# A change to a kernel

A Trainium2 kernel in Tile. Each change is traced through the code before it is run; then its result is given, and at the end why.

## The inputs

From the reference program:

~~~python
D_MODEL = 1024
BATCH = 1
SEQ = 1024
DEPTH = 1
N_MIXERS = 2
EPS = 1e-6
GDN_QK_HEADS = 8
GDN_V_HEADS = 16
GDN_HEAD_DIM = 128
GDN_CONV = 4
GDN_CHUNK = 64
GDN_QK_W = GDN_QK_HEADS * GDN_HEAD_DIM
GDN_V_W = GDN_V_HEADS * GDN_HEAD_DIM
GDN_CONV_W = 2 * GDN_QK_W + GDN_V_W
GDN_IN = GDN_CONV_W + GDN_V_W + 2 * GDN_V_HEADS
NSA_HEADS = 16
NSA_GROUPS = 4
NSA_HPG = NSA_HEADS // NSA_GROUPS
NSA_HEAD_DIM = 64
NSA_CMP_LEN = 32
NSA_CMP_STRIDE = 16
NSA_SLC_LEN = 64
NSA_TOP_K = 8
NSA_WINDOW = 512
NSA_QBLOCK = 128
NSA_Q_W = NSA_HEADS * NSA_HEAD_DIM
NSA_KV_W = NSA_GROUPS * NSA_HEAD_DIM
NSA_IN = 2 * NSA_Q_W + 6 * NSA_KV_W + 3 * NSA_HEADS
REL_BUCKETS = 32
REL_MAX_DIST = 128
NEG_INF = -1e30
kernel_name = 'hybrid_gdn_nsa_adaln'
_drawn_inputs = setup_inputs
def setup_inputs(seed: int = 0) -> dict:
    key = jax.random.key(seed)
    ks = jax.random.split(key, 20)
    n_a = (DEPTH + N_MIXERS - 1) // N_MIXERS
    n_b = DEPTH // N_MIXERS
    nrm = lambda k, shape, scale: jax.random.normal(k, shape, jnp.float32) * scale
    dt = jnp.exp(jax.random.uniform(ks[7], (n_a, GDN_V_HEADS), jnp.float32, math.log(1e-3), math.log(1e-1)))
    return {
        'x': nrm(ks[0], (BATCH, SEQ, D_MODEL), 1.0),
        'c': nrm(ks[1], (BATCH, D_MODEL), 1.0),
        'ada_w': nrm(ks[2], (DEPTH, D_MODEL, 3 * D_MODEL), D_MODEL ** -0.5),
        'ada_b': nrm(ks[3], (DEPTH, 3 * D_MODEL), 0.01),
        'norm_g': 1.0 + nrm(ks[4], (DEPTH, D_MODEL), 0.05),
        'gdn_w_in': nrm(ks[5], (n_a, D_MODEL, GDN_IN), D_MODEL ** -0.5),
        'gdn_conv_w': nrm(ks[6], (n_a, GDN_CONV, GDN_CONV_W), GDN_CONV ** -0.5),
        'gdn_a_log': jnp.log(jax.random.uniform(ks[8], (n_a, GDN_V_HEADS), jnp.float32, 1.0, 16.0)),
        'gdn_dt_bias': dt + jnp.log(-jnp.expm1(-dt)),
        'gdn_norm_w': 1.0 + nrm(ks[9], (n_a, GDN_HEAD_DIM), 0.05),
        'gdn_w_out': nrm(ks[10], (n_a, GDN_V_W, D_MODEL), GDN_V_W ** -0.5),
        'nsa_w_in': nrm(ks[11], (n_b, D_MODEL, NSA_IN), D_MODEL ** -0.5),
        'nsa_cmp_pos': nrm(ks[12], (n_b, 2, NSA_CMP_LEN, NSA_HEAD_DIM), 0.1),
        'nsa_cmp_w1': nrm(ks[13], (n_b, 2, NSA_CMP_LEN * NSA_HEAD_DIM, NSA_HEAD_DIM), (NSA_CMP_LEN * NSA_HEAD_DIM) ** -0.5),
        'nsa_cmp_w2': nrm(ks[14], (n_b, 2, NSA_HEAD_DIM, NSA_HEAD_DIM), NSA_HEAD_DIM ** -0.5),
        'nsa_w_out': nrm(ks[15], (n_b, NSA_Q_W, D_MODEL), NSA_Q_W ** -0.5),
        'rel_bias': nrm(ks[16], (REL_BUCKETS, NSA_HEADS), 0.5),
        'final_g': 1.0 + nrm(ks[17], (D_MODEL,), 0.05),
    }
def setup_inputs(seed=0):
    import zlib
    import numpy as np
    out = dict(_drawn_inputs(seed))
    spreads = {}
    factors = {'ada_b': 5.087}
    for name, (base, spread) in spreads.items():
        noise = np.random.default_rng([zlib.crc32(name.encode()), seed]).standard_normal(out[name].shape)
        drawn = base * np.exp(spread * noise) if base else spread * noise
        out[name] = jnp.asarray(drawn.astype(out[name].dtype))
    for name, factor in factors.items():
        out[name] = (out[name] * factor).astype(out[name].dtype)
    return out
~~~

## The kernel

This version passes the check below. Parts that the changes do not touch are left out, as marked.

~~~python
import itertools
from contextlib import ExitStack
import concourse.bass as bass
import concourse.tile as tile
from concourse import mybir
from concourse._compat import with_exitstack
from concourse.masks import make_identity
F32 = mybir.dt.float32
F32R = mybir.dt.float32r
BF16 = mybir.dt.bfloat16
AF = mybir.ActivationFunctionType
ALU = mybir.AluOpType
PSUM = bass.MemoryType.PSUM
DRAM = bass.MemoryType.DRAM
P = 128
EPS = 1e-6
NEG = -1e30
LAG = 4
NLAST = 3
START = 20000
D_R, D_V, D_S = 500, 600, 700
ON_PE = ()
EV_ACT = (0, 1, 3, 5, 7)
XB, WB = 8, 3
MM_HALF = 3 * 8
MM = 216
@with_exitstack
def gdn_layer(ctx: ExitStack, tc: tile.TileContext, x, c, ada_w, ada_b, norm_g, w_in, conv_w, a_log, dt_bias,
              norm_w, w_out, final_g, out):
    nc = tc.nc
    B, T, D = x.shape
    KT = D // P
    NT = T // P
    HQ = 8
    HV = 16
    NTAP = conv_w.shape[1]
    TH = 512
    NHALF = T // TH
    NCT = 32
# ... lines 40 to 43 left out
    dram = ctx.enter_context(tc.tile_pool(name="dram", bufs=1, space=DRAM))
    const = ctx.enter_context(tc.tile_pool(name="const", bufs=1))
    wpool = ctx.enter_context(tc.tile_pool(name="wpool", bufs=2))
    ident = const.tile([P, P], F32, name="ident")
    make_identity(nc, ident)
    ones = const.tile([P, P], F32, name="ones")
    nc.gpsimd.memset(ones, 1.0)
    neg_half = const.tile([P, 8], F32, name="neg_half")
    nc.gpsimd.memset(neg_half, -0.5)
    pos_half = const.tile([P, 8], F32, name="pos_half")
    nc.gpsimd.memset(pos_half, 0.5)
    eps_c = const.tile([P, 1], F32, name="eps_c")
    nc.gpsimd.memset(eps_c, EPS)
    act0 = const.tile([P, 1], F32, name="act0")
    nc.scalar.activation(act0, eps_c, AF.Silu)
    triu = const.tile([P, P], F32, name="triu")
    nc.gpsimd.affine_select(triu, ones, pattern=[[1, P]], compare_op=ALU.is_ge, fill=0.0, base=0,
                            channel_multiplier=-1)
    mask = const.tile([P, P], F32, name="mask")
    nc.vector.tensor_scalar(mask, triu, -1.0, -NEG, op0=ALU.add, op1=ALU.mult)
    cols = const.tile([P, 41], F32, name="cols")
    taps = const.tile([P, NTAP, NCT], F32, name="taps")
    scale_c = const.tile([P, KT], F32, name="scale_c")
    shift_c = const.tile([P, KT], F32, name="shift_c")
    normw_c = cols[:, 40:41]
    GS = [P, NT, HV]
    beta = const.tile(GS, F32, name="beta")
    ngc = const.tile(GS, F32, name="ngc")
    egc = const.tile(GS, F32, name="egc")
    negc = const.tile(GS, F32, name="negc")
    kdec = const.tile(GS, F32, name="kdec")
    gle = const.tile(GS, F32, name="gle")
    o_dram = dram.tile([HV, P, T], F32, name="o_dram")
    gc_dram = dram.tile([NT, HV, P], F32, name="gc_dram")
    gate_dram = dram.tile([KT, P], F32, name="gate_dram")
    sh = ExitStack()
    hpool = sh.enter_context(tc.tile_pool(name="hpool", bufs=1, side="right"))
    h_hi = hpool.tile([P, KT, T], F32R, name="h_hi")
    h_lo = hpool.tile([P, KT, T], F32R, name="h_lo")
    def split(raw, hi, lo):
        nc.scalar.copy(hi, raw)
        nc.gpsimd.tensor_tensor(lo, raw, hi.bitcast(F32), op=ALU.subtract)
    wv = w_in.rearrange("(k p) n -> p k n", p=P)
    def load_w(c0, m, pool, hi_tag="whi", lo_tag="wlo", bufs=2):
        hi = pool.tile([P, KT, P], F32R, name=hi_tag, tag=hi_tag, bufs=bufs)
        lo = pool.tile([P, KT, P], F32R, name=lo_tag, tag=lo_tag, bufs=bufs)
        for k4 in range(0, KT, 4):
            ks = slice(k4, k4 + 4)
            raw = wpool.tile([P, 4, P], F32, name="wraw", tag="wraw", bufs=3)
            nc.sync.dma_start(out=raw[:, :, :m], in_=wv[:, ks, c0:c0 + m])
            split(raw[:, :, :m], hi[:, ks, :m], lo[:, ks, :m])
        return hi, lo
    def project_k(w, m, half, ps, k):
        hi, lo = w
        s = slice(half * TH, (half + 1) * TH)
        nc.tensor.matmul(ps[:m], lhsT=hi[:, k, :m], rhs=h_hi[:, k, s], start=(k == 0), stop=False)
        nc.tensor.matmul(ps[:m], lhsT=hi[:, k, :m], rhs=h_lo[:, k, s], start=False, stop=False)
        nc.tensor.matmul(ps[:m], lhsT=lo[:, k, :m], rhs=h_hi[:, k, s], start=False, stop=(k == KT - 1))
    pp = ctx.enter_context(tc.tile_pool(name="pp", bufs=1, space=PSUM))
    nbuf = {"pj": 2, "tr": 2}
    banks = ["pj", "pj", "ks", "oq", "ts", "pot"]
    def bank(tag, shape=(P, TH)):
        return pp.tile(list(shape), F32, name=tag, tag=tag, bufs=nbuf.get(tag, 1))
    p0 = ExitStack()
    q0 = p0.enter_context(tc.tile_pool(name="q0", bufs=1))
    rows = q0.tile([41, P], F32, name="rows")
    nc.scalar.dma_start(out=rows[0:8], in_=c.rearrange("b (k p) -> (b k) p", p=P))
    nc.scalar.dma_start(out=rows[8:16], in_=norm_g.rearrange("b (k p) -> (b k) p", p=P))
    nc.scalar.dma_start(out=rows[16:40], in_=ada_b.rearrange("b (k p) -> (b k) p", p=P))
    nc.scalar.dma_start(out=rows[40:41], in_=norm_w)
    crow = q0.tile([P, P], F32, name="crow")
    nc.scalar.dma_start(out=crow, in_=conv_w.rearrange("j (k p) -> (j k) p", p=P))
    pt = bank("tr")
    nc.tensor.transpose(pt[:, :41], rows, ident[:41, :41])
    nc.scalar.copy(cols[:, 8:], pt[:, 8:41])
    nc.scalar.activation(cols[:, 0:8], pt[:, 0:8], AF.Silu)
    ptc = bank("tr", (P, P))
    nc.tensor.transpose(ptc, crow, ident)
    nc.scalar.copy(taps.rearrange("p j k -> p (j k)"), ptc)
    xT = q0.tile([P, KT, T], F32, name="xT")
    rstd = q0.tile([P, NT], F32, name="rstd")
    xts, diags = [], []
    av = ada_w.rearrange("(k p) (s i n) -> p k s i n", p=P, s=3, n=P)
    was, accss = {}, {}
    def x_load(t):
        xt = q0.tile([P, D], F32, name="xt", tag="xt", bufs=XB)
        nc.sync.dma_start(out=xt, in_=x[t * P:(t + 1) * P, :])
        xts.append(xt)
    def x_stat(t):
        r = rstd[:, t:t + 1]
        xn = q0.tile([P, D], BF16, name="xn", tag="xn", bufs=1)
        nc.scalar.activation(xn, xts[t], AF.Square, scale=D ** -0.5, accum_out=r)
        nc.gpsimd.tensor_tensor(r, r, eps_c, op=ALU.add)
        nc.gpsimd.tensor_tensor(r, r, neg_half[:, :1], op=ALU.pow)
        dg = q0.tile([P, P], F32, name="dg", tag="dg", bufs=4)
        nc.gpsimd.tensor_tensor(dg, ident, r.to_broadcast([P, P]), op=ALU.mult)
        diags.append(dg)
    def x_turn(t):
        for kk in range(2):
            px = bank(banks[(2 * t + kk) % 6], (P, 4, P))
            for j in range(4):
                nc.tensor.matmul(px[:, j], lhsT=xts[t][:, (4 * kk + j) * P:(4 * kk + j + 1) * P], rhs=diags[t],
                                 start=True, stop=True)
            if kk == 0 and t in EV_ACT:
                nc.scalar.copy(xT[:, 0:4, t * P:(t + 1) * P], px)
            else:
                nc.vector.tensor_copy(xT[:, 4 * kk:4 * kk + 4, t * P:(t + 1) * P], px)
    def ada_load(i):
        wa = q0.tile([P, KT, 2, P], F32, name="wa", tag="wa", bufs=WB)
        for s in range(2):
            nc.sync.dma_start(out=wa[:, :, s], in_=av[:, :, s, i])
        was[i] = wa
    def ada_slice(wa, accs, ks=range(KT)):
        for k in ks:
            if k == 0:
                nc.vector.tensor_scalar_mul(accs, wa[:, 0], cols[:, 0:1])
            else:
                nc.vector.scalar_tensor_tensor(accs, wa[:, k], cols[:, k:k + 1], accs, op0=ALU.mult, op1=ALU.add)
    def ada(i, ks=range(KT)):
        if i not in accss:
            accss[i] = q0.tile([P, 2, P], F32, name="accs", tag="accs", bufs=3)
        ada_slice(was[i], accss[i], ks)
    def modulate(i):
        pm = bank("tr")
        for s in range(2):
            if i in ON_PE:
                for k in range(KT):
                    nc.tensor.matmul(pm[:, s:s + 1], lhsT=was[i][:, k, s], rhs=cols[:, k:k + 1], start=(k == 0),
                                     stop=(k == KT - 1))
            else:
                nc.tensor.matmul(pm[:, s:s + 1], lhsT=accss[i][:, s], rhs=ones[:, 0:1], start=True, stop=True)
        nc.vector.tensor_tensor(shift_c[:, i:i + 1], pm[:, 0:1], cols[:, 16 + i:17 + i], op=ALU.add)
        nc.vector.tensor_scalar(scale_c[:, i:i + 1], pm[:, 1:2], cols[:, 24 + i:25 + i], 1.0, op0=ALU.add,
                                op1=ALU.add)
        nc.vector.tensor_tensor(scale_c[:, i:i + 1], scale_c[:, i:i + 1], cols[:, 8 + i:9 + i], op=ALU.mult)
        for hf in range(NHALF):
            s = slice(hf * TH, (hf + 1) * TH)
            nc.scalar.activation(xT[:, i, s], xT[:, i, s], AF.Identity, scale=scale_c[:, i:i + 1],
                                 bias=shift_c[:, i:i + 1])
            nc.scalar.copy(h_hi[:, i, s], xT[:, i, s])
            nc.gpsimd.tensor_tensor(h_lo[:, i, s], xT[:, i, s], h_hi[:, i, s].bitcast(F32), op=ALU.subtract)
    first = [(8 * P, P), (0, P), (BA0, 2 * HV)]
    w0, acc0 = [], []
    raw0 = []
    def first_w(j, load=False):
        c0, m = first[j]
        if load:
            raw = q0.tile([P, D], F32, name="w0raw", tag="xt", bufs=XB)[:, :KT * m].rearrange("p (k n) -> p k n", n=m)
            nc.sync.dma_start(out=raw, in_=wv[:, :, c0:c0 + m])
            raw0.append(raw)
            return
        hi, lo = [q0.tile([P, KT, m], F32R, name=f"w0{x}{j}") for x in ("hi", "lo")]
        split(raw0[j], hi, lo)
        w0.append((hi, lo))
    def first_project(i):
        if not acc0:
            acc0.extend([bank(banks[2 * j + hf]) for hf in range(NHALF)] for j in range(3))
        for hf in range(NHALF):
            for j in range(3):
                project_k(w0[j], first[j][1], hf, acc0[j][hf], i)
    with tc.manual_schedule(engines={nc.tensor.engine, nc.vector.engine, nc.scalar.engine, nc.gpsimd.engine}):
        for t in range(4):
            x_load(t)
        ada_load(0)
        for t in range(4, NT):
            x_load(t)
        first_w(0, True)
        ada_load(1)
        first_w(1, True)
        first_w(2, True)
        ada_load(2)
        for t in range(3):
            x_stat(t)
        for t in range(NT):
            x_turn(t)
            if t + 3 < NT:
                x_stat(t + 3)
            if 0 not in ON_PE and t >= 2:
                ada(0, range(2 * t - 4, min(2 * t - 2, KT)))
            if t >= 5:
                first_w(t - 5)
        modulate(0)
        if 1 not in ON_PE:
            ada(1)
        for i in range(KT):
            if i + 3 < KT:
                ada_load(i + 3)
            if i + 2 < KT and i + 2 not in ON_PE:
                ada(i + 2)
            if i + 1 < KT:
                modulate(i + 1)
            first_project(i)
    p0.close()
    cp = ctx.enter_context(tc.tile_pool(name="cp", bufs=2))
    TTs = [cp.tile([P, 4, 2, P], F32, name=f"TT{i}", bufs=1) for i in range(3)]
    for t in TTs:
        nc.gpsimd.memset(t, 0.0)
    TE = cp.tile([96, 8, 64], F32, name="TE", bufs=1)
    nc.gpsimd.memset(TE[0:64], 0.0)
    class Conv:
        def __init__(self, ct):
            self.ct, self.prev = ct, None
        def __call__(self, ps, dst, tag="xb", bufs=2):
            xb = cp.tile([P, TH + NTAP - 1], F32, name="xb", tag=tag, bufs=bufs)
# ... lines 248 to 254 left out
            for j in range(1, NTAP):
                nc.vector.scalar_tensor_tensor(dst, xb[:, j:j + TH], tp[:, j], dst, op0=ALU.mult, op1=ALU.add)
            nc.scalar.activation(dst, dst, AF.Silu)
            self.prev = xb
    def new_kq():
        return [cp.tile([P, 2, TH], F32, name="kq", tag="kq", bufs=4) for _ in range(NHALF)]
    kq0 = new_kq()
    for j, ct in ((0, 8), (1, 0)):
        cv = Conv(ct)
        for hf in range(NHALF):
            cv(acc0[j][hf], kq0[hf][:, j], tag="vtok", bufs=3)
    def project(w, m, half):
        ps = bank("pj")
        hi, lo = w
        sl = slice(half * TH, (half + 1) * TH)
        for k in range(KT):
            for n, (a, b) in enumerate(((hi, h_hi), (hi, h_lo), (lo, h_hi))):
                nc.tensor.matmul(ps[:m], lhsT=a[:, k, :m], rhs=b[:, k, sl], start=(k == 0 and n == 0),
                                 stop=(k == KT - 1 and n == 2))
                yield MM
        return ps
    def trans():
        return bank("tr", (P, 4, P))
    gt = cp.tile([P, 1024], F32, name="gt", tag="at", bufs=2)
# ... lines 279 to 284 left out
    ba = cp.tile([2 * HV, T], F32, name="ba", tag="ua", bufs=1)
    for hf in range(NHALF):
        nc.scalar.copy(ba[:, hf * TH:(hf + 1) * TH], acc0[2][hf][:2 * HV])
    pba = trans().rearrange("p a b -> p (a b)")[:, :256].rearrange("p (n c) -> p n c", c=2 * HV)
    for n in range(NT):
        nc.tensor.transpose(pba[:, n], ba[:, n * P:(n + 1) * P], ident[:2 * HV, :2 * HV])
    nc.scalar.activation(beta, pba[:, :, 0:HV], AF.Sigmoid)
    nc.vector.tensor_tensor(v3(yv), pba[:, :, HV:], dtb[:, None, :].to_broadcast(GS), op=ALU.add)
    nc.scalar.activation(u, yv, AF.Abs)
    nc.scalar.activation(u, u, AF.Exp, scale=-1.0)
# ... lines 295 to 315 left out
    nc.vector.tensor_scalar_mul(negc, egc, -1.0)
    nc.vector.tensor_tensor(kdec, v3(pgc[:, 1]), ngc, op=ALU.add)
    nc.scalar.activation(kdec, kdec, AF.Exp)
    def proj_kq(gi, kq):
        for j, ct in ((0, 8 + gi), (1, gi)):
            w = load_w(ct * P, P, wpool)
            cv = Conv(ct)
            for hf in range(NHALF):
                if j == 0:
                    kq.append(cp.tile([P, 2, TH], F32, name="kq", tag="kq", bufs=4))
                ps = yield from project(w, P, hf)
                cv(ps, kq[hf][:, j])
    class Group:
        pass
    def stage_a(gi, G):
        kq, h0 = G.kq, 2 * gi
        G.em, G.ktok, G.rinv, G.oeps, G.brk, G.bkd, G.TT = [], [], [], [], [], [], []
        ats = []
        D1 = dram.tile([16, P, 32], F32, name="D1", tag="D1", bufs=2)
        D2 = dram.tile([16, 4, 16, 2, 32], F32, name="D2", tag="D2", bufs=2)
        em = cp.tile([P, NT, 2, P], F32, name="em", tag="em", bufs=2)
# ... lines 337 to 343 left out
        for hf in range(NHALF):
            n0 = 4 * hf
            ssk = cp.tile([P, 4], F32, name="ssk", tag="ssk")
            ssq = cp.tile([P, 4], F32, name="ssq", tag="ssq")
            ktok = cp.tile([P, 4, P], F32, name="ktok", tag="ktok", bufs=4)
# ... lines 349 to 362 left out
            rinv = cp.tile([P, 4], F32, name="rinv", tag="rinv", bufs=4)
            nc.gpsimd.tensor_tensor(rinv, ssk, pos_half[:, :4], op=ALU.pow)
            nc.vector.reciprocal(ssk, ssk)
            oeps = cp.tile([P, 4], F32, name="oeps", tag="oeps", bufs=4)
            nc.vector.tensor_scalar(oeps, ssq, EPS, EPS * P, op0=ALU.add, op1=ALU.mult)
            brk = cp.tile([P, 4, 2], F32, name="brk", tag="brk", bufs=4)
            nc.vector.tensor_tensor(brk, beta[:, n0:n0 + 4, h0:h0 + 2], ssk[:, :, None].to_broadcast([P, 4, 2]),
                                    op=ALU.mult)
            bkd = cp.tile([P, 4, 2], F32, name="bkd", tag="bkd", bufs=4)
# ... lines 372 to 375 left out
        for hf in range(NHALF):
            em, brk = G.em[hf], G.brk[hf]
            at = cp.tile([P, 8, P], F32, name="at", tag="at", bufs=2)
# ... lines 379 to 392 left out
        ua = cp.tile([P, 32, 32], F32, name="ua", tag="ua", bufs=1)
# ... lines 394 to 396 left out
        tb = cp.tile([P, 16, 32], F32, name="tb", tag="tb", bufs=1)
        tm = cp.tile([P, 136], F32, name="tm", tag="tm", bufs=1)
# ... lines 399 to 402 left out
        for j in range(31):
            mm, ln = j // 2 + 1, 31 - j
            tmv = tm[:, :mm * ln].rearrange("p (m l) -> p m l", l=ln)
            nc.vector.tensor_tensor(tmv, tb[:, :mm, j:j + 1].to_broadcast([P, mm, ln]),
                                    ua[:, j:j + 1, j + 1:].to_broadcast([P, mm, ln]), op=ALU.mult)
            nc.vector.tensor_tensor(tb[:, :mm, j + 1:], tb[:, :mm, j + 1:], tmv, op=ALU.subtract)
        for p in range(2):
            nc.sync.dma_start(out=D2[:, :, :, p, :].rearrange("u b m i -> (u b) m i"), in_=tb[64 * p:64 * p + 64])
        yield 0, 40000
        for hf in range(NHALF):
            TT = TTs[(2 * gi + hf) % 3]
            G.TT.append(TT)
            at = ats[hf]
            tt = TT.rearrange("p n h c -> p (n h) c")
            us = slice(8 * hf, 8 * hf + 8)
            for b in range(4):
                bs = slice(32 * b, 32 * b + 32)
                nc.sync.dma_start(out=tt[bs, :, bs], in_=D2[us, b].rearrange("u m p i -> (m p) u i"))
            nc.vector.transpose(TE[0:32, :, 0:32], tt[0:32, :, 0:32])
            nc.vector.transpose(TE[32:64, :, 32:64], tt[32:64, :, 32:64])
            nc.vector.transpose(TE[64:96, :, 0:32], tt[64:96, :, 64:96])
            v8 = lambda t: t.rearrange("p a (b c) -> p (a b) c", c=64)
            pa = v8(trans())
            for u in range(8):
                nc.tensor.matmul(pa[32:64, u, :32], lhsT=at[0:32, u, 32:64], rhs=TE[0:32, u, 0:32], start=True,
                                 stop=True)
                nc.tensor.matmul(pa[96:128, u, :32], lhsT=at[64:96, u, 96:128], rhs=TE[64:96, u, 0:32], start=True,
                                 stop=True, tile_position=(64, 96))
            yield 400, 1000
            pn = cp.tile([P, 8, 32], F32, name="pn", tag="pn2", bufs=1)
            nc.scalar.mul(pn[32:64], pa[32:64, :, :32], -1.0)
            nc.vector.tensor_scalar_mul(pn[96:128], pa[96:128, :, :32], -1.0)
            px = v8(trans())
            for u in range(8):
                nc.tensor.matmul(px[0:32, u, :32], lhsT=pn[32:64, u], rhs=tt[32:64, u, 32:64], start=True, stop=True)
                nc.tensor.matmul(px[64:96, u, :32], lhsT=pn[96:128, u], rhs=tt[96:128, u, 96:128], start=True,
                                 stop=True, tile_position=(96, 64))
                nc.tensor.matmul(px[32:64, u, :32], lhsT=tt[32:64, u, 32:64], rhs=pn[32:64, u], start=True, stop=True)
            yield 1000, 1200
            nc.vector.tensor_copy(tt[0:32, :, 32:64], px[0:32, :, :32])
            nc.vector.tensor_copy(tt[64:96, :, 96:128], px[64:96, :, :32])
            nc.scalar.copy(TE[32:64, :, 0:32], px[32:64, :, :32])
            pb = v8(trans())
            for u in range(8):
                nc.tensor.matmul(pb[64:128, u], lhsT=at[0:64, u, 64:128], rhs=TE[0:64, u], start=True, stop=True)
            yield 430, 1000
            pn2 = cp.tile([P, 8, 64], F32, name="pn2", tag="pn2", bufs=1)
            nc.scalar.mul(pn2[64:128], pb[64:128], -1.0)
            pc = v8(trans())
            for u in range(8):
                nc.tensor.matmul(pc[0:64, u], lhsT=pn2[64:128, u], rhs=tt[64:128, u, 64:128], start=True, stop=True)
            nc.vector.tensor_copy(tt[0:64, :, 64:128], pc[0:64])
            yield 430, 1000
    def values(gi, G, more):
        G.vtok = []
        def turn(vT, h, hf):
            pv = trans()
            for j in range(4):
                nc.tensor.transpose(pv[:, j], vT[:, j * P:(j + 1) * P], ident)
            nc.vector.tensor_tensor(G.vtok[hf][:, :, h], pv, G.rinv[hf][:, :, None].to_broadcast([P, 4, P]),
                                    op=ALU.mult)
        last = None
        for h in range(2):
            ct = 16 + 2 * gi + h
            w = load_w(ct * P, P, wpool)
            cv = Conv(ct)
            for hf in range(NHALF):
                if h == 0:
                    G.vtok.append(cp.tile([P, 4, 2, P], F32, name="vtok", tag="vtok", bufs=3))
                ps = yield from project(w, P, hf)
                vT = cp.tile([P, TH], F32, name="vT", tag="vT")
                cv(ps, vT)
                if last is not None:
                    turn(*last)
                    yield 430
                last = (vT, h, hf)
        for n, cost in enumerate(more if more is not None else []):
            if n == MM_HALF:
                turn(*last)
                last = None
                yield 430
            yield cost
        if last is not None:
            turn(*last)
            yield 430
    def out_gate(gi, G):
        G.gated = [0, 0]
        G.sz = [cp.tile([P, 2, TH], F32, name="sz", tag="sz") for _ in range(NHALF)]
        w = [load_w(Z0 + (2 * gi + h) * P, P, wpool) for h in range(2)]
        for hf, h in ((0, 0), (0, 1), (1, 1), (1, 0)):
            ps = yield from project(w[h], P, hf)
            nc.scalar.activation(G.sz[hf][:, h], ps, AF.Silu)
            G.gated[hf] += 1
    def scan(gi, G):
        h0 = 2 * gi
        st = cp.tile([P, 2, P], F32, name="st", tag="st", bufs=1)
        late = []
        def finish(n, o):
            hf, j = divmod(n, 4)
            pot = bank("pot", (P, 2, P))
            for h in range(2):
                nc.tensor.transpose(pot[:, h], o[:, h], ident)
            oT = cp.tile([P, 2, P], F32, name="oT", tag="oT")
            nc.scalar.mul(oT, pot, normw_c)
            nc.gpsimd.tensor_tensor(oT, oT, G.sz[hf][:, :, j * P:(j + 1) * P], op=ALU.mult)
            nc.sync.dma_start(out=o_dram[h0:h0 + 2, :, n * P:(n + 1) * P].rearrange("h e t -> e h t"), in_=oT)
        def can_finish():
            return getattr(G, "gated", [0, 0])[late[0][0] // 4] == 2
        def second(n, po, vh, o):
# ... lines 512 to 518 left out
            sso = cp.tile([P, 2], F32, name="sso", tag="sso")
            junk = cp.tile([P, P], BF16, name="junk", tag="junk", bufs=1)
# ... lines 521 to 527 left out
        for n in range(NT):
# ... lines 529 to 537 left out
            if n > 0:
                nc.tensor.matmul(pks[:, 0], lhsT=kq[:, 0, js], rhs=st, start=True, stop=True)
                r = cp.tile([P, 2, P], F32, name="r", tag="r", bufs=1)
# ... lines 541 to 546 left out
                if n < NT - 1:
                    sg = cp.tile([P, 2, P], F32, name="sg", tag="sg", bufs=1)
# ... lines 549 to 553 left out
            o = cp.tile([P, 2, P], F32, name="o", tag="o", bufs=LAG + 2)
            vh = cp.tile([P, 2, P], F32, name="vh", tag="vh")
# ... lines 556 to 558 left out
            if n < NT - 1:
                vd = cp.tile([P, 2, P], F32, name="vd", tag="vd")
# ... lines 561 to 576 left out
        second(*pend)
        yield 430, 6000
        while late:
            if can_finish():
                finish(*late.pop(0))
            yield 215, 2500
    def residual_gate():
        gate_c = const.tile([P, KT], F32, name="gate_c")
        pgt = trans()
        for i in range(KT):
            wa = cp.tile([P, KT, P], F32, name="wag", tag="at", bufs=2)
            nc.sync.dma_start(out=wa, in_=av[:, :, 2, i])
            accs = cp.tile([P, P], F32, name="accg", tag="pn2", bufs=1)
            ada_slice(wa, accs)
            yield 0, 5000
            nc.tensor.matmul(pgt[:, 0, i:i + 1], lhsT=accs, rhs=ones[:, 0:1], start=True, stop=True)
            yield 100, 0
        nc.vector.tensor_tensor(gate_c, pgt[:, 0, :KT], cols[:, 32:40], op=ALU.add)
        yield 0, 1000
        nc.tensor.transpose(pgt[:KT, 1], gate_c, ident)
        yield 100, 0
        gate_r = cp.tile([KT, P], F32, name="gate_r", tag="pn2", bufs=1)
        nc.scalar.copy(gate_r, pgt[:KT, 1])
        nc.sync.dma_start(out=gate_dram, in_=gate_r)
    def drive(streams, filler, start=0):
        now = 0
        ready = [[start, st] for st in streams]
        fill = itertools.chain(*filler)
        while ready:
            for e in ready:
                if e[0] <= now:
                    try:
                        cost, delay = next(e[1])
                        now += cost
                        e[0] = now + delay
                    except StopIteration:
                        ready.remove(e)
                    break
            else:
                nxt = min(e[0] for e in ready)
                cost = next(fill, None)
                now = nxt if cost is None else now + cost
        for _ in fill:
            pass
    with tc.manual_schedule(engines={nc.tensor.engine}):
        Gs = [Group() for _ in range(HQ)]
        Gs[0].kq = kq0
        for gi in range(-1, HQ):
            streams, filler = [], []
            if gi >= 0:
                streams.append(scan(gi, Gs[gi]))
                if gi > 0:
                    filler.append(out_gate(gi, Gs[gi]))
            if gi + 1 < HQ:
                streams.append(stage_a(gi + 1, Gs[gi + 1]))
                more = None
                if gi + 2 < HQ:
                    Gs[gi + 2].kq = []
                    more = proj_kq(gi + 2, Gs[gi + 2].kq)
                if gi < 0:
                    filler += [more, values(0, Gs[0], None), out_gate(0, Gs[0])]
                else:
                    filler.append(values(gi + 1, Gs[gi + 1], more))
            if gi == HQ - 1:
                streams.append(residual_gate())
            drive(streams, filler, start=START if gi < 0 else 0)
    sh.close()
    p3 = ctx.enter_context(tc.tile_pool(name="p3", bufs=2, side="right"))
    fg = p3.tile([P, D], F32, name="fg", tag="fg", bufs=1)
    nc.sync.dma_start(out=fg, in_=final_g[None, :].to_broadcast([P, D]))
    gate_b = p3.tile([P, D], F32, name="gate_b", tag="gate_b", bufs=1)
    nc.sync.dma_start(out=gate_b, in_=gate_dram.rearrange("k p -> (k p)")[None, :].to_broadcast([P, D]))
    banks = ["pj", "pj", "tr", "tr", "ks", "oq", "ts", "pot"]
    def load_wo(kt, pool, hi_tag="whi", lo_tag="wlo", bufs=2):
        whi = pool.tile([P, D], F32R, name="wohi", tag=hi_tag, bufs=bufs)
        wlo = pool.tile([P, D], F32R, name="wolo", tag=lo_tag, bufs=bufs)
        for hf in range(2):
            s = slice(hf * TH, (hf + 1) * TH)
            raw = wpool.tile([P, TH], F32, name="woraw", tag="wraw", bufs=3)
            nc.sync.dma_start(out=raw, in_=w_out[kt * P:(kt + 1) * P, s])
            split(raw, whi[:, s], wlo[:, s])
        return whi, wlo
    def load_g(kt, tg, hi_tag, lo_tag, pool, bh, bl):
        src = cp.tile([P, TH], F32, name="gsrc", tag="vT")
        nc.sync.dma_start(out=src, in_=o_dram[kt, :, tg * TH:(tg + 1) * TH])
        ghi = pool.tile([P, TH], F32R, name="ghi", tag=hi_tag, bufs=bh)
        glo = pool.tile([P, TH], F32R, name="glo", tag=lo_tag, bufs=bl)
        nc.scalar.copy(ghi, src)
        nc.vector.tensor_tensor(glo, src, ghi.bitcast(F32), op=ALU.subtract)
        return ghi, glo
    def out_product(acc, t, kt, hf, gw, ww):
        (ghi, glo), (whi, wlo) = gw, ww
        ts, s = slice(t * P, (t + 1) * P), slice(hf * TH, (hf + 1) * TH)
        for n, (a, b) in enumerate(((ghi, whi), (ghi, wlo), (glo, whi))):
            nc.tensor.matmul(acc[t][hf], lhsT=a[:, ts], rhs=b[:, s], start=(kt == 0 and n == 0),
                             stop=(kt == HV - 1 and n == 2))
    wlast = None
    for tg in range(2):
        acc = [[bank(banks[2 * t + hf]) for hf in range(2)] for t in range(4)]
        for kt in range(HV - NLAST):
            ww = load_wo(kt, wpool)
            gw = load_g(kt, tg, "ktok", "vtok", cp, 4, 3)
            for t in range(4):
                for hf in range(2):
                    out_product(acc, t, kt, hf, gw, ww)
        last = range(HV - NLAST, HV)
        if wlast is None:
            wlast = [load_wo(kt, p3, "wh", "wl", NLAST) for kt in last]
        glast = [load_g(kt, tg, "gh", "gl", p3, NLAST, NLAST) for kt in last]
        for t in range(4):
            rs = slice((tg * 4 + t) * P, (tg * 4 + t + 1) * P)
            xr = p3.tile([P, D], F32, name="xr", tag="xr")
            nc.sync.dma_start(out=xr, in_=x[rs, :])
            yt = p3.tile([P, D], F32, name="yt", tag="yt")
            ss = p3.tile([P, 2], F32, name="ss", tag="ss")
# ... lines 692 to 705 left out
_INS = ["x", "c", "ada_w", "ada_b", "norm_g", "gdn_w_in", "gdn_conv_w", "gdn_a_log", "gdn_dt_bias", "gdn_norm_w",
        "gdn_w_out", "final_g"]
def kernel(**inputs):
# ... lines 709 to 713 left out
    for name in _INS:
        a = np.ascontiguousarray(inputs[name])
        arrays[f"in_{name}"] = a
        args.append(nc.dram_tensor(f"in_{name}", a.shape, mybir.dt.from_np(a.dtype), kind="ExternalInput").ap())
    args.append(nc.dram_tensor("out_0", inputs["x"].shape, F32, kind="ExternalOutput").ap())
# ... lines 719 to 723 left out
~~~

## The check

Each version is built for the chip and then run in the instruction-level simulator with its race detector on. The run must end, and the outputs must be finite and agree with the reference within bounds. A version can fail by a data race, a semaphore race, a deadlock, NaN or inf, wrong values, a read of memory that it has not written, or a refusal by the build. The simulator fills memory that was never written with NaN and refuses most reads of bytes that still belong to an earlier tile. Tile gives a tile its slot at its first write; tiles of one tag take their slots in the order in which the code first writes them, while other ready work may be reordered; a deadlock over slots is found when the kernel is built.

## Change 1, to the kernel above

~~~diff
--- before.py
+++ after.py
@@ -17,10 +17,16 @@
 NEG = -1e30
 LAG = 4
 NLAST = 3
-START = 20000
+START = 25000
+NOG = 48
+LEV1 = True
 D_R, D_V, D_S = 500, 600, 700
-ON_PE = ()
-EV_ACT = (0, 1, 3, 5, 7)
+ON_PE = (0,)
+NW2, NW3 = 0, 0
+PRE = (2, 5)
+SC_ACT = ()
+WA0 = 7
+EV_ACT = (0, 1, 3, 5)
 XB, WB = 8, 3
 MM_HALF = 3 * 8
 MM = 216
@@ -54,8 +60,6 @@
     nc.gpsimd.memset(pos_half, 0.5)
     eps_c = const.tile([P, 1], F32, name="eps_c")
     nc.gpsimd.memset(eps_c, EPS)
-    act0 = const.tile([P, 1], F32, name="act0")
-    nc.scalar.activation(act0, eps_c, AF.Silu)
     triu = const.tile([P, P], F32, name="triu")
     nc.gpsimd.affine_select(triu, ones, pattern=[[1, P]], compare_op=ALU.is_ge, fill=0.0, base=0,
                             channel_multiplier=-1)
@@ -84,7 +88,10 @@
         nc.scalar.copy(hi, raw)
         nc.gpsimd.tensor_tensor(lo, raw, hi.bitcast(F32), op=ALU.subtract)
     wv = w_in.rearrange("(k p) n -> p k n", p=P)
+    ahead = {}
     def load_w(c0, m, pool, hi_tag="whi", lo_tag="wlo", bufs=2):
+        if c0 in ahead:
+            return ahead.pop(c0)
         hi = pool.tile([P, KT, P], F32R, name=hi_tag, tag=hi_tag, bufs=bufs)
         lo = pool.tile([P, KT, P], F32R, name=lo_tag, tag=lo_tag, bufs=bufs)
         for k4 in range(0, KT, 4):
@@ -113,18 +120,23 @@
     nc.scalar.dma_start(out=rows[40:41], in_=norm_w)
     crow = q0.tile([P, P], F32, name="crow")
     nc.scalar.dma_start(out=crow, in_=conv_w.rearrange("j (k p) -> (j k) p", p=P))
-    pt = bank("tr")
-    nc.tensor.transpose(pt[:, :41], rows, ident[:41, :41])
-    nc.scalar.copy(cols[:, 8:], pt[:, 8:41])
-    nc.scalar.activation(cols[:, 0:8], pt[:, 0:8], AF.Silu)
-    ptc = bank("tr", (P, P))
-    nc.tensor.transpose(ptc, crow, ident)
-    nc.scalar.copy(taps.rearrange("p j k -> p (j k)"), ptc)
+    def columns():
+        pt = bank("tr")
+        nc.tensor.transpose(pt[:, :41], rows, ident[:41, :41])
+        nc.scalar.copy(cols[:, 8:], pt[:, 8:41])
+        nc.scalar.activation(cols[:, 0:8], pt[:, 0:8], AF.Silu)
+        ptc = bank("tr", (P, P))
+        nc.tensor.transpose(ptc, crow, ident)
+        nc.scalar.copy(taps.rearrange("p j k -> p (j k)"), ptc)
     xT = q0.tile([P, KT, T], F32, name="xT")
     rstd = q0.tile([P, NT], F32, name="rstd")
-    xts, diags = [], []
+    xts = []
     av = ada_w.rearrange("(k p) (s i n) -> p k s i n", p=P, s=3, n=P)
     was, accss = {}, {}
+    def keep_warm(n):
+        warm = bank("tr")
+        for _ in range(n):
+            nc.tensor.matmul(warm[:, :P], lhsT=ones, rhs=ident, start=True, stop=True)
     def x_load(t):
         xt = q0.tile([P, D], F32, name="xt", tag="xt", bufs=XB)
         nc.sync.dma_start(out=xt, in_=x[t * P:(t + 1) * P, :])
@@ -135,15 +147,16 @@
         nc.scalar.activation(xn, xts[t], AF.Square, scale=D ** -0.5, accum_out=r)
         nc.gpsimd.tensor_tensor(r, r, eps_c, op=ALU.add)
         nc.gpsimd.tensor_tensor(r, r, neg_half[:, :1], op=ALU.pow)
-        dg = q0.tile([P, P], F32, name="dg", tag="dg", bufs=4)
-        nc.gpsimd.tensor_tensor(dg, ident, r.to_broadcast([P, P]), op=ALU.mult)
-        diags.append(dg)
+    def x_scale(t):
+        if t in SC_ACT:
+            nc.scalar.mul(xts[t], xts[t], rstd[:, t:t + 1])
+        else:
+            nc.vector.tensor_scalar_mul(xts[t], xts[t], rstd[:, t:t + 1])
     def x_turn(t):
         for kk in range(2):
             px = bank(banks[(2 * t + kk) % 6], (P, 4, P))
             for j in range(4):
-                nc.tensor.matmul(px[:, j], lhsT=xts[t][:, (4 * kk + j) * P:(4 * kk + j + 1) * P], rhs=diags[t],
-                                 start=True, stop=True)
+                nc.tensor.transpose(px[:, j], xts[t][:, (4 * kk + j) * P:(4 * kk + j + 1) * P], ident)
             if kk == 0 and t in EV_ACT:
                 nc.scalar.copy(xT[:, 0:4, t * P:(t + 1) * P], px)
             else:
@@ -155,13 +168,16 @@
         was[i] = wa
     def ada_slice(wa, accs, ks=range(KT)):
         for k in ks:
-            if k == 0:
-                nc.vector.tensor_scalar_mul(accs, wa[:, 0], cols[:, 0:1])
+            a = accs[:, k % 2]
+            if k < 2:
+                nc.vector.tensor_scalar_mul(a, wa[:, k], cols[:, k:k + 1])
             else:
-                nc.vector.scalar_tensor_tensor(accs, wa[:, k], cols[:, k:k + 1], accs, op0=ALU.mult, op1=ALU.add)
+                nc.vector.scalar_tensor_tensor(a, wa[:, k], cols[:, k:k + 1], a, op0=ALU.mult, op1=ALU.add)
+        if KT - 1 in ks:
+            nc.vector.tensor_tensor(accs[:, 0], accs[:, 0], accs[:, 1], op=ALU.add)
     def ada(i, ks=range(KT)):
         if i not in accss:
-            accss[i] = q0.tile([P, 2, P], F32, name="accs", tag="accs", bufs=3)
+            accss[i] = q0.tile([P, 2, 2, P], F32, name="accs", tag="accs", bufs=3)
         ada_slice(was[i], accss[i], ks)
     def modulate(i):
         pm = bank("tr")
@@ -171,7 +187,7 @@
                     nc.tensor.matmul(pm[:, s:s + 1], lhsT=was[i][:, k, s], rhs=cols[:, k:k + 1], start=(k == 0),
                                      stop=(k == KT - 1))
             else:
-                nc.tensor.matmul(pm[:, s:s + 1], lhsT=accss[i][:, s], rhs=ones[:, 0:1], start=True, stop=True)
+                nc.tensor.matmul(pm[:, s:s + 1], lhsT=accss[i][:, 0, s], rhs=ones[:, 0:1], start=True, stop=True)
         nc.vector.tensor_tensor(shift_c[:, i:i + 1], pm[:, 0:1], cols[:, 16 + i:17 + i], op=ALU.add)
         nc.vector.tensor_scalar(scale_c[:, i:i + 1], pm[:, 1:2], cols[:, 24 + i:25 + i], 1.0, op0=ALU.add,
                                 op1=ALU.add)
@@ -195,44 +211,63 @@
         hi, lo = [q0.tile([P, KT, m], F32R, name=f"w0{x}{j}") for x in ("hi", "lo")]
         split(raw0[j], hi, lo)
         w0.append((hi, lo))
-    def first_project(i):
+    def first_project(i, hfs):
         if not acc0:
             acc0.extend([bank(banks[2 * j + hf]) for hf in range(NHALF)] for j in range(3))
-        for hf in range(NHALF):
-            for j in range(3):
+        for hf in hfs:
+            for j in (2, 0, 1):
                 project_k(w0[j], first[j][1], hf, acc0[j][hf], i)
     with tc.manual_schedule(engines={nc.tensor.engine, nc.vector.engine, nc.scalar.engine, nc.gpsimd.engine}):
-        for t in range(4):
+        act0 = q0.tile([P, 1], F32, name="act0")
+        nc.scalar.activation(act0, eps_c, AF.Silu)
+        keep_warm(18)
+        for t in range(NT):
             x_load(t)
-        ada_load(0)
-        for t in range(4, NT):
-            x_load(t)
-        first_w(0, True)
+            if t == WA0:
+                ada_load(0)
+        for j in range(2):
+            first_w(j, True)
         ada_load(1)
-        first_w(1, True)
         first_w(2, True)
         ada_load(2)
         for t in range(3):
             x_stat(t)
+        x_scale(0)
         for t in range(NT):
+            if t + 1 < NT:
+                x_scale(t + 1)
+            if t == NT - 1:
+                first_w(0)
             x_turn(t)
+            if t == 0:
+                columns()
             if t + 3 < NT:
                 x_stat(t + 3)
-            if 0 not in ON_PE and t >= 2:
-                ada(0, range(2 * t - 4, min(2 * t - 2, KT)))
-            if t >= 5:
-                first_w(t - 5)
+            if 0 not in ON_PE and t >= 6:
+                ada(0, range(4 * t - 24, 4 * t - 20))
+        first_w(1)
         modulate(0)
-        if 1 not in ON_PE:
-            ada(1)
+        keep_warm(NW2)
+        first_w(2)
+        for i in (1, 2):
+            if i not in ON_PE:
+                ada(i)
+        if 1 in ON_PE:
+            modulate(1)
+            keep_warm(NW3)
         for i in range(KT):
             if i + 3 < KT:
                 ada_load(i + 3)
-            if i + 2 < KT and i + 2 not in ON_PE:
+            if i > 0 and i + 2 < KT and i + 2 not in ON_PE:
                 ada(i + 2)
-            if i + 1 < KT:
+            if i == 0:
+                first_project(0, [0])
+            if i + 1 < KT and (i > 0 or 1 not in ON_PE):
                 modulate(i + 1)
-            first_project(i)
+            first_project(i, [1] if i == 0 else [0, 1])
+            if i in PRE:
+                c0 = (9, 1)[PRE.index(i)] * P
+                ahead[c0] = load_w(c0, P, wpool)
     p0.close()
     cp = ctx.enter_context(tc.tile_pool(name="cp", bufs=2))
     TTs = [cp.tile([P, 4, 2, P], F32, name=f"TT{i}", bufs=1) for i in range(3)]
@@ -258,11 +293,6 @@
             self.prev = xb
     def new_kq():
         return [cp.tile([P, 2, TH], F32, name="kq", tag="kq", bufs=4) for _ in range(NHALF)]
-    kq0 = new_kq()
-    for j, ct in ((0, 8), (1, 0)):
-        cv = Conv(ct)
-        for hf in range(NHALF):
-            cv(acc0[j][hf], kq0[hf][:, j], tag="vtok", bufs=3)
     def project(w, m, half):
         ps = bank("pj")
         hi, lo = w
@@ -288,7 +318,6 @@
     pba = trans().rearrange("p a b -> p (a b)")[:, :256].rearrange("p (n c) -> p n c", c=2 * HV)
     for n in range(NT):
         nc.tensor.transpose(pba[:, n], ba[:, n * P:(n + 1) * P], ident[:2 * HV, :2 * HV])
-    nc.scalar.activation(beta, pba[:, :, 0:HV], AF.Sigmoid)
     nc.vector.tensor_tensor(v3(yv), pba[:, :, HV:], dtb[:, None, :].to_broadcast(GS), op=ALU.add)
     nc.scalar.activation(u, yv, AF.Abs)
     nc.scalar.activation(u, u, AF.Exp, scale=-1.0)
@@ -316,6 +345,12 @@
     nc.vector.tensor_scalar_mul(negc, egc, -1.0)
     nc.vector.tensor_tensor(kdec, v3(pgc[:, 1]), ngc, op=ALU.add)
     nc.scalar.activation(kdec, kdec, AF.Exp)
+    nc.scalar.activation(beta, pba[:, :, 0:HV], AF.Sigmoid)
+    kq0 = new_kq()
+    for j, ct in ((0, 8), (1, 0)):
+        cv = Conv(ct)
+        for hf in range(NHALF):
+            cv(acc0[j][hf], kq0[hf][:, j], tag="vtok", bufs=3)
     def proj_kq(gi, kq):
         for j, ct in ((0, 8 + gi), (1, gi)):
             w = load_w(ct * P, P, wpool)
@@ -409,50 +444,54 @@
         for p in range(2):
             nc.sync.dma_start(out=D2[:, :, :, p, :].rearrange("u b m i -> (u b) m i"), in_=tb[64 * p:64 * p + 64])
         yield 0, 40000
-        for hf in range(NHALF):
-            TT = TTs[(2 * gi + hf) % 3]
-            G.TT.append(TT)
-            at = ats[hf]
-            tt = TT.rearrange("p n h c -> p (n h) c")
-            us = slice(8 * hf, 8 * hf + 8)
-            for b in range(4):
-                bs = slice(32 * b, 32 * b + 32)
-                nc.sync.dma_start(out=tt[bs, :, bs], in_=D2[us, b].rearrange("u m p i -> (m p) u i"))
-            nc.vector.transpose(TE[0:32, :, 0:32], tt[0:32, :, 0:32])
-            nc.vector.transpose(TE[32:64, :, 32:64], tt[32:64, :, 32:64])
-            nc.vector.transpose(TE[64:96, :, 0:32], tt[64:96, :, 64:96])
-            v8 = lambda t: t.rearrange("p a (b c) -> p (a b) c", c=64)
-            pa = v8(trans())
-            for u in range(8):
-                nc.tensor.matmul(pa[32:64, u, :32], lhsT=at[0:32, u, 32:64], rhs=TE[0:32, u, 0:32], start=True,
-                                 stop=True)
-                nc.tensor.matmul(pa[96:128, u, :32], lhsT=at[64:96, u, 96:128], rhs=TE[64:96, u, 0:32], start=True,
-                                 stop=True, tile_position=(64, 96))
-            yield 400, 1000
-            pn = cp.tile([P, 8, 32], F32, name="pn", tag="pn2", bufs=1)
-            nc.scalar.mul(pn[32:64], pa[32:64, :, :32], -1.0)
-            nc.vector.tensor_scalar_mul(pn[96:128], pa[96:128, :, :32], -1.0)
-            px = v8(trans())
-            for u in range(8):
-                nc.tensor.matmul(px[0:32, u, :32], lhsT=pn[32:64, u], rhs=tt[32:64, u, 32:64], start=True, stop=True)
-                nc.tensor.matmul(px[64:96, u, :32], lhsT=pn[96:128, u], rhs=tt[96:128, u, 96:128], start=True,
-                                 stop=True, tile_position=(96, 64))
-                nc.tensor.matmul(px[32:64, u, :32], lhsT=tt[32:64, u, 32:64], rhs=pn[32:64, u], start=True, stop=True)
-            yield 1000, 1200
-            nc.vector.tensor_copy(tt[0:32, :, 32:64], px[0:32, :, :32])
-            nc.vector.tensor_copy(tt[64:96, :, 96:128], px[64:96, :, :32])
-            nc.scalar.copy(TE[32:64, :, 0:32], px[32:64, :, :32])
-            pb = v8(trans())
-            for u in range(8):
-                nc.tensor.matmul(pb[64:128, u], lhsT=at[0:64, u, 64:128], rhs=TE[0:64, u], start=True, stop=True)
-            yield 430, 1000
-            pn2 = cp.tile([P, 8, 64], F32, name="pn2", tag="pn2", bufs=1)
-            nc.scalar.mul(pn2[64:128], pb[64:128], -1.0)
-            pc = v8(trans())
-            for u in range(8):
-                nc.tensor.matmul(pc[0:64, u], lhsT=pn2[64:128, u], rhs=tt[64:128, u, 64:128], start=True, stop=True)
-            nc.vector.tensor_copy(tt[0:64, :, 64:128], pc[0:64])
-            yield 430, 1000
+        G.ats, G.D2 = ats, D2
+        yield from levels(gi, G, 0)
+        if not LEV1:
+            yield from levels(gi, G, 1)
+    def levels(gi, G, hf):
+        TT = TTs[(2 * gi + hf) % 3]
+        G.TT.append(TT)
+        at = G.ats[hf]
+        tt = TT.rearrange("p n h c -> p (n h) c")
+        us = slice(8 * hf, 8 * hf + 8)
+        for b in range(4):
+            bs = slice(32 * b, 32 * b + 32)
+            nc.sync.dma_start(out=tt[bs, :, bs], in_=G.D2[us, b].rearrange("u m p i -> (m p) u i"))
+        nc.vector.transpose(TE[0:32, :, 0:32], tt[0:32, :, 0:32])
+        nc.vector.transpose(TE[32:64, :, 32:64], tt[32:64, :, 32:64])
+        nc.vector.transpose(TE[64:96, :, 0:32], tt[64:96, :, 64:96])
+        v8 = lambda t: t.rearrange("p a (b c) -> p (a b) c", c=64)
+        pa = v8(trans())
+        for u in range(8):
+            nc.tensor.matmul(pa[32:64, u, :32], lhsT=at[0:32, u, 32:64], rhs=TE[0:32, u, 0:32], start=True,
+                             stop=True)
+            nc.tensor.matmul(pa[96:128, u, :32], lhsT=at[64:96, u, 96:128], rhs=TE[64:96, u, 0:32], start=True,
+                             stop=True, tile_position=(64, 96))
+        yield 400, 1000
+        pn = cp.tile([P, 8, 32], F32, name="pn", tag="pn2", bufs=1)
+        nc.scalar.mul(pn[32:64], pa[32:64, :, :32], -1.0)
+        nc.vector.tensor_scalar_mul(pn[96:128], pa[96:128, :, :32], -1.0)
+        px = v8(trans())
+        for u in range(8):
+            nc.tensor.matmul(px[0:32, u, :32], lhsT=pn[32:64, u], rhs=tt[32:64, u, 32:64], start=True, stop=True)
+            nc.tensor.matmul(px[64:96, u, :32], lhsT=pn[96:128, u], rhs=tt[96:128, u, 96:128], start=True,
+                             stop=True, tile_position=(96, 64))
+            nc.tensor.matmul(px[32:64, u, :32], lhsT=tt[32:64, u, 32:64], rhs=pn[32:64, u], start=True, stop=True)
+        yield 1000, 1200
+        nc.vector.tensor_copy(tt[0:32, :, 32:64], px[0:32, :, :32])
+        nc.vector.tensor_copy(tt[64:96, :, 96:128], px[64:96, :, :32])
+        nc.scalar.copy(TE[32:64, :, 0:32], px[32:64, :, :32])
+        pb = v8(trans())
+        for u in range(8):
+            nc.tensor.matmul(pb[64:128, u], lhsT=at[0:64, u, 64:128], rhs=TE[0:64, u], start=True, stop=True)
+        yield 430, 1000
+        pn2 = cp.tile([P, 8, 64], F32, name="pn2", tag="pn2", bufs=1)
+        nc.scalar.mul(pn2[64:128], pb[64:128], -1.0)
+        pc = v8(trans())
+        for u in range(8):
+            nc.tensor.matmul(pc[0:64, u], lhsT=pn2[64:128, u], rhs=tt[64:128, u, 64:128], start=True, stop=True)
+        nc.vector.tensor_copy(tt[0:64, :, 64:128], pc[0:64])
+        yield 430, 1000
     def values(gi, G, more):
         G.vtok = []
         def turn(vT, h, hf):
@@ -586,10 +625,10 @@
         for i in range(KT):
             wa = cp.tile([P, KT, P], F32, name="wag", tag="at", bufs=2)
             nc.sync.dma_start(out=wa, in_=av[:, :, 2, i])
-            accs = cp.tile([P, P], F32, name="accg", tag="pn2", bufs=1)
+            accs = cp.tile([P, 2, P], F32, name="accg", tag="pn2", bufs=1)
             ada_slice(wa, accs)
             yield 0, 5000
-            nc.tensor.matmul(pgt[:, 0, i:i + 1], lhsT=accs, rhs=ones[:, 0:1], start=True, stop=True)
+            nc.tensor.matmul(pgt[:, 0, i:i + 1], lhsT=accs[:, 0], rhs=ones[:, 0:1], start=True, stop=True)
             yield 100, 0
         nc.vector.tensor_tensor(gate_c, pgt[:, 0, :KT], cols[:, 32:40], op=ALU.add)
         yield 0, 1000
@@ -621,12 +660,15 @@
     with tc.manual_schedule(engines={nc.tensor.engine}):
         Gs = [Group() for _ in range(HQ)]
         Gs[0].kq = kq0
+        gates = {}
         for gi in range(-1, HQ):
             streams, filler = [], []
             if gi >= 0:
+                if LEV1:
+                    streams.append(levels(gi, Gs[gi], 1))
                 streams.append(scan(gi, Gs[gi]))
                 if gi > 0:
-                    filler.append(out_gate(gi, Gs[gi]))
+                    filler.append(gates.pop(gi, None) or out_gate(gi, Gs[gi]))
             if gi + 1 < HQ:
                 streams.append(stage_a(gi + 1, Gs[gi + 1]))
                 more = None
@@ -637,6 +679,9 @@
                     filler += [more, values(0, Gs[0], None), out_gate(0, Gs[0])]
                 else:
                     filler.append(values(gi + 1, Gs[gi + 1], more))
+            if gi == HQ - 2:
+                gates[gi + 1] = out_gate(gi + 1, Gs[gi + 1])
+                filler.append(itertools.islice(gates[gi + 1], NOG))
             if gi == HQ - 1:
                 streams.append(residual_gate())
             drive(streams, filler, start=START if gi < 0 else 0)
@@ -685,7 +730,7 @@
         glast = [load_g(kt, tg, "gh", "gl", p3, NLAST, NLAST) for kt in last]
         for t in range(4):
             rs = slice((tg * 4 + t) * P, (tg * 4 + t + 1) * P)
-            xr = p3.tile([P, D], F32, name="xr", tag="xr")
+            xr = cp.tile([P, D], F32, name="xr", tag="kq", bufs=4)
             nc.sync.dma_start(out=xr, in_=x[rs, :])
             yt = p3.tile([P, D], F32, name="yt", tag="yt")
             ss = p3.tile([P, 2], F32, name="ss", tag="ss")
~~~

### Trace

1. The diff in order.
   - Constants: `START`, `NOG = 48`, `LEV1 = True`, `ON_PE = (0,)`, `PRE = (2, 5)`, `WA0 = 7`.
   - `act0` moves from `const` into `q0`.
   - `load_w` gains the dict `ahead`, on tags `whi`/`wlo`.
   - `columns()` wraps the two transposes through `tr`; `keep_warm` adds matmuls into `tr`.
   - `x_scale` replaces the `dg` diagonals, and `x_turn` uses transposes.
   - `ada_slice` keeps two partial sums, so `accs` becomes [P,2,2,P].
   - `first_project` takes `hfs`, and the first manual region is reordered.
   - `beta` and the `kq0` convolutions move after `kdec`.
   - `levels` is cut from `stage_a`, and half 1 becomes its own stream one trip later (tags `pn2`, `tr`, `at`, buffers `TE`, `TTs`).
   - `accg` becomes [P,2,P] in tag `pn2`; `gates` uses `islice`; `xr` moves to tag `kq`.

2. Space while `q0` is open, per partition, rounding small tiles to 32 bytes. `const` as printed: five 512s, six gate tiles at 512, `cols` 192, six at 32, which is 6016. `hpool` 65536. `wpool` 16384 + 6144 = 22528. `q0`: `rows` and `crow` 1024, `xT` 32768, `rstd` 32, `xt` 32768, `xn` 2048, `accs` 6144, `wa` 24576, `w0` tiles 18432, `act0` 32, which is 117824. The total is 211904 against about 208 KiB, so the printed tiles leave about 900 bytes. Lines left out could add tiles; the printed sum fits.

3. Does `x_scale` overwrite `xts[t]` before `x_stat(t)` has read it? `x_stat` 0, 1, 2 are issued first, then `x_scale(0)`. Trip 0 issues `x_scale(1)`, `x_turn(0)`, `columns()`, `x_stat(3)`; trip 2 issues `x_scale(3)`, with `x_stat(3)` two trips back. At trip 7 the guard `t + 1 < NT` stops it. Tile tracks the in-place write, so the transposes see scaled rows.

4. Are `cols` and `taps` written before use? `columns()` comes after `x_turn(0)`. The first readers are `modulate(0)` and `ada(1)`, after the loop. `modulate(0)` takes the `ON_PE` branch: `was[0][:, k, s]` against `cols[:, k:k + 1]`, column 0 finished before column 1 starts in the same bank. The Trainium skill's PSUM page says a start flag clears bits and not data, so the finished column keeps its value.

5. Slots of `tr` in that region: `warm`, `pt`, `ptc`, then the `pm` tiles, with two buffers. `warm` has no reader and is free after its 18 matmuls; the others are evacuated before the next need. `keep_warm(0)` writes nothing and so takes no slot.

6. `ada_slice`: k = 0 and 1 multiply into halves 0 and 1; k = 2..7 accumulate by parity; `KT - 1 in ks` adds half 1 into half 0. `modulate` reads `[:, 0, s]` and the gate reads `accs[:, 0]`, and the shapes agree. `ada(1)` and `ada(2)` run before the loop and `ada(3)` at i = 1, each once.

7. `ahead` holds c0 = 9·128 and 1·128. `proj_kq(1)` asks for ct 9 and then 1, and pops both. It is the first filler at gi = -1, so the two `whi` slots free before `values(0)` loads. The keys match and the order is consistent.

8. Does the late `beta` hold `pba` in a cycle? It depends on `pba` alone, and that code lies outside both manual regions. Lines 295 to 315 are left out. Nothing printed before the new place reads `beta`.

9. `TTs`: trip gi scans slots 2gi and 2gi+1 (mod 3), and `stage_a(gi+1)` writes slot 2gi+2, which is distinct. `levels(gi, 1)` is first in the stream list, so `G.TT` has its second entry before `scan` starts. `TE` is shared with `levels(gi+1, 0)`, which comes only after `yield 0, 40000`; half 1 needs about 5000 to 8000. Where `scan` reads `TT[1]` is left out.

10. `islice(gates[7], 48)` runs two projects of 24 yields; the second `ps` waits in `pj` until the next trip resumes the generator. `xr` is 4096 bytes, the size of a `kq` slot. Both close.

11. Tag `pn2` has one buffer. Who writes it in the last trip, gi = 7? Formerly only `residual_gate`, since no `stage_a` runs there. Now `streams` is `levels(7, 1)`, `scan(7)`, `residual_gate()`, so `pn`, `pn2` and `accg` all compete for one slot.

12. `drive` by hand at gi = 7, all entries at 0. `levels` goes first: `pa` matmuls, `yield 400, 1000`, so now = 400 and it is ready at 1400. `scan` goes next with its first cost, which is in a left-out line; n = 0 skips `pks`, and the printed scan costs are 215 and 430, so now is likely below 1400. `levels` is not ready and `scan` is in its delay, so `residual_gate` runs: `accg` is written by `ada_slice(wa, accs)`, then `yield 0, 5000`. Its reader, `nc.tensor.matmul(pgt[:, 0, i:i + 1], lhsT=accs[:, 0], ...)`, comes only at 5000 or later.

13. At about 1400 `levels` resumes. It creates `pn` in tag `pn2`, writes it on ScalarE and VectorE, then issues the `px` matmuls with `lhsT=pn[32:64, u]`. The first write of `pn` needs the slot of `accg`, which frees only after the `pgt` matmul. Under `tc.manual_schedule(engines={nc.tensor.engine})` TensorE takes code order, so `pgt` stands behind the `px` matmuls. Those wait for `pn`, `pn` waits for `accg`, and `accg` waits for `pgt`: a cycle.

14. Could another engine break it? The writes to `pn` are free to move, but their slot is not, since first writes in one tag follow code order and `accg` precedes `pn`. TensorE cannot advance `pgt`. If the unseen first cost of `scan` were 1000 or more, `pn` would come first. Then `accg` would fall between `pn` and `pn2`: the fourth `levels` step comes near 5030 at the earliest, and the gate's matmul no sooner than 5000 after its own first step, which is past 1400. Unless other costs delay `levels` past that, `pc` also precedes `pgt`, and the same cycle closes through `pn2`.

15. Weighing: the space sum is narrow but fits on printed lines, and the first region and the rotation of `TTs` hold. The one fault found is the single `pn2` slot shared by `levels(7, 1)` and `residual_gate` under a fixed TensorE order. It does not depend on run-time timing, because the emission order is fixed by `drive`. The forecast is a deadlock over slots, found at the build.

Verdict before the run: it deadlocks (chance of passing: 7 in 100).

### Result

The version deadlocked.

~~~text
DeadlockException: Deadlock detected!
Tile xr_10337 (needed by I-10338, InstDMACopy from kernel.py::734) is waiting for a slot of tag 'kq' of pool 'cp' (bufs=4); all of that tag's slots are held by kq_7943, kq_7989, xr_10267, xr_10302.
Tile wohi_9699 (needed by I-9703, InstTensorCopy from kernel.py::88) is waiting for a slot of tag 'whi' of pool 'wpool' (bufs=2); all of that tag's slots are held by whi_9061, whi_9071.
Tile woraw_9745 (needed by I-9746, InstDMACopy from kernel.py::701) is waiting for a slot of tag 'wraw' of pool 'wpool' (bufs=3); all of that tag's slots are held by woraw_9701, woraw_9705, woraw_9741.
Tile gsrc_9829 (needed by I-9830, InstDMACopy from kernel.py::706) is waiting for a slot of tag 'vT' of pool 'cp' (bufs=2); all of that tag's slots are held by gsrc_9749, gsrc_9789.
Tile ghi_9791 (needed by I-9793, InstTensorCopy from kernel.py::709) is waiting for a slot of tag 'ktok' of pool 'cp' (bufs=4); all of that tag's slots are held by ghi_9711, ghi_9751, ktok_8165, ktok_8307.
Tile glo_9752 (needed by I-9754, InstTensorTensor from kernel.py::710) is waiting for a slot of tag 'vtok' of pool 'cp' (bufs=3); all of that tag's slots are held by glo_9712, vtok_8795, vtok_8844.
Tile wag_9347 (needed by I-9348, InstDMACopy from kernel.py::627) is waiting for a slot of tag 'at' of pool 'cp' (bufs=2); all of that tag's slots are held by at_8463, wag_9287.
Tile pn_9197 (needed by I-9198, InstActivation from kernel.py::472) is waiting for a slot of tag 'pn2' of pool 'cp' (bufs=1); all of that tag's slots are held by accg_9184.
If the tiles on a line above must be live at the same time, raise bufs= for their tag or give some of them another tag.
  line 764, in kernel: with tile.TileContext(nc) as tc:
~~~

## Trying a fix

Step 13 found it: the message's pn_9197 waits for the single pn2 slot held by accg_9184; its other lines queue behind that. The accumulator needs a slot that levels never writes: tb, 2048 bytes, idle after stage_a(7), costs no space and keeps LEV1.

~~~diff
--- before.py
+++ after.py
@@ -626,5 +626,5 @@
             wa = cp.tile([P, KT, P], F32, name="wag", tag="at", bufs=2)
             nc.sync.dma_start(out=wa, in_=av[:, :, 2, i])
-            accs = cp.tile([P, 2, P], F32, name="accg", tag="pn2", bufs=1)
+            accs = cp.tile([P, 2, P], F32, name="accg", tag="tb", bufs=1)
             ada_slice(wa, accs)
             yield 0, 5000
~~~

The accumulator of 1024 bytes fits the tb slot, free once the D2 copies of the last stage_a have read it. Then pn and pn2 wait only for earlier TensorE work, and each accg only for the previous pgt matmul. gate_r may stay in pn2, since a DMA reads it. Risks are a fault hidden behind this one: scan reading the second TT too early, or xr in kq through left-out lines. Chance of passing: 84 in 100.

The patched version passed the check.

The pass confirms that a slot apart from `pn2` cures the fault for the check; the patched version was not run on a chip. All of the change is kept. That no left-out line of `scan` writes `tb` was assumed from the printed uses. `accg` keeps one buffer there, and `gate_r` stays in `pn2` behind a DMA reader, so no other printed place needs mending.

## Why change 1 failed

The rule comes from the check's description and the code: tiles of one tag are first written in code order, and `tc.manual_schedule` holds TensorE to code order as well. So a tile in a tag of one buffer must have its TensorE reader emitted before any TensorE work that needs the tag's next tile. Before the change all of `levels` ran inside `stage_a`, which the last trip lacks, so `residual_gate` was the only printed writer of `pn2` there.

On a chip. The build stops while the instructions are being ordered, so no program exists and nothing reaches a chip.

The trace in hindsight. Steps 11 to 13 decided it. The space sum of step 2 recounts to 211904 and leaves about 900 bytes. The printed ids put `accg` before `pn`, which bears out the order that step 12 could only call likely, since it rested on the left-out first cost of `scan`. The fallback of step 14 was not run. Steps 8 and 9 also leaned on left-out lines; the patched version leaves the late `beta` and the printed order of `levels` and `scan` as they were, and passes. Step 10 closed `xr` by size alone; its line in the message was work held up behind the cycle, since the patched version keeps `xr` in `kq`.

To carry over. When a generator is moved into a trip beside another, list the single-buffer tags both write, then run `drive` by hand to see whether a tile of one is first written before the other's tile of that tag, while its TensorE reader is emitted after TensorE work that needs the other's tile. Where TensorE is held to code order, that is a deadlock.
